# A change to a kernel

A Trainium2 kernel in raw Bass. Each change is traced through the code before it is run; then its result is given, and at the end why.

## The inputs

From the reference program:

~~~python
D_MODEL = 1024
BATCH = 1
SEQ = 1024
DEPTH = 1
DEC_BATCH = 1
DEC_SEQ = 32
PAST_LEN = 256
CHUNK = 64
D_SSM = D_MODEL // 2
SSM_GROUP_DIM = 16
SSM_GROUPS = D_SSM // SSM_GROUP_DIM
SSM_STATE = 64
D_POOL = D_MODEL // 2
POOL_WINDOWS = (2, 4, 8, 16)
POOL_GROUPS = len(POOL_WINDOWS)
POOL_GROUP_DIM = D_POOL // POOL_GROUPS
POOL_OUT_DIM = D_MODEL // POOL_GROUPS
POOL_MAXW = max(POOL_WINDOWS)
POOL_HIST = POOL_MAXW - 1
D_FF = 2816
D_IN_PROJ = D_SSM + D_POOL + 2 * D_MODEL
EPS = 1e-6
DT_MIN = 1e-3
DT_MAX = 1e-1
kernel_name = "gated_s5_pool_macaron_stream_step"
~~~

The reference program's inputs, by name, type and shape:

~~~text
x_prompt: float32 [1, 1024, 1024]
x_sample: float32 [1, 32, 1024]
state_ssm_re: float32 [1, 1, 32, 64]
state_ssm_im: float32 [1, 1, 32, 64]
cache_pool: float32 [1, 1, 15, 512]
ffn1_pre_g: float32 [1, 1024]
ffn1_w_in: float32 [1, 1024, 5632]
ffn1_w_out: float32 [1, 2816, 1024]
ffn1_post_g: float32 [1, 1024]
mix_pre_g: float32 [1, 1024]
w_in: float32 [1, 1024, 3072]
b_in: float32 [1, 3072]
ssm_lambda_re: float32 [1, 32, 64]
ssm_lambda_im: float32 [1, 32, 64]
ssm_log_step: float32 [1, 32]
ssm_b_re: float32 [1, 32, 64, 16]
ssm_b_im: float32 [1, 32, 64, 16]
ssm_c_re: float32 [1, 32, 16, 64]
ssm_c_im: float32 [1, 32, 16, 64]
ssm_d: float32 [1, 512]
ssm_w_glu: float32 [1, 512, 2048]
ssm_b_glu: float32 [1, 2048]
pool_w: float32 [1, 4, 128, 256]
pool_scale: float32 [1, 1024]
w_out: float32 [1, 1024, 1024]
mix_post_g: float32 [1, 1024]
ffn2_pre_g: float32 [1, 1024]
ffn2_w_in: float32 [1, 1024, 5632]
ffn2_w_out: float32 [1, 2816, 1024]
ffn2_post_g: float32 [1, 1024]
~~~

## The kernel

This version passes the check below. Parts that the changes do not touch are left out, as marked.

~~~python
from contextlib import ExitStack
from math import pi, sqrt
import numpy as np
import concourse.bass as bass
from concourse import mybir
F32 = mybir.dt.float32
F32R = mybir.dt.float32r
I32 = mybir.dt.int32
ACT = mybir.ActivationFunctionType
ALU = mybir.AluOpType
ds = bass.ds
P = 128
D = 1024
DT = D // P
# ... lines 15 to 17 left out
L = 8
KP, KS = SEQ // L, DEC // L
K = KP + KS
T = L * K
NB = 3
BW = T // NB
G, GC, NS = 32, 16, 64
NPAIR = G // 2
DS = 512
# ... lines 27 to 30 left out
V_PRE1, V_POST1, V_PREM, V_POSTM, V_PRE2, V_POST2, V_PSC, V_BIN, V_BGLU, V_D = 0, 8, 16, 24, 32, 40, 48, 56, 80, 96
# ... lines 32 to 36 left out
def of(f, x):
    if not isinstance(x, Along):
        return f(x)
    v = [f(x.a * k + x.b) for k in range(x.n)]
    step = v[1] - v[0]
    assert all(q - p == step for p, q in zip(v, v[1:])), v
    return v[0] if step == 0 else x.i * step + v[0]
class Plan:
    def __init__(self):
        self.unit, self.block, self.last = {}, {}, []
        self.n = 0
    def add(self, key, units, blocks_of_unit, together=False):
# ... lines 49 to 73 left out
UNITS = len(plan.last)
def layer(nc, a, outs):
    (y_prompt, y_sample, re_prompt, im_prompt, pool_prompt, re_sample, im_sample, pool_sample) = outs
    ctx = ExitStack()
    with ctx:
        def sb(name, shape, dt=F32, on=ctx):
            return on.enter_context(nc.sbuf_tensor(name, shape, dt))
        def sem(name):
            return ctx.enter_context(nc.semaphore(name))
        def scratch(name, shape):
            return nc.dram_tensor(name, shape, F32, kind="Internal").ap()
        h_dram = scratch("h_dram", (P, DT, T))
        u_dram = scratch("u_dram", (4, P, T))
# ... lines 87 to 94 stand in the diff
        rstd = sb("rstd", [P, T])
        ident = sb("ident", [P, P])
        ones = sb("ones", [P, P])
        vecs = sb("vecs", [P, P])
        ta = sb("ta", [P, 2, BW])
        tb = sb("tb", [P, 2, BW])
        std = sb("std", [P, BW])
        rpost = sb("rpost", [P, BW])
        sq = sb("sq", [P, 2, BW])
        ssum = sb("ssum", [P, 2, BW])
# ... lines 105 to 109 left out
        y_hi, y_lo, pl_hi, pl_lo = z_hi[:, 0:4], z_lo[:, 0:4], z_hi[:, 4:8], z_lo[:, 4:8]
# ... lines 111 to 121 left out
        with ExitStack() as s:
# ... lines 123 to 133 left out
            wlo = sb("wlo", [P, 2, NPAIR, 16], F32, s)
            whi = sb("whi", [P, 2, NPAIR, 8], F32, s)
            ctmp = sb("ctmp", [P, 2, NPAIR * GC], F32, s)
# ... lines 137 to 147 left out
            taps = sb("taps", [P, 2 * P], F32, s)
# ... lines 149 to 152 left out
            dst_ = sb("dst_", [P, 8], F32, s)
            bst = sb("bst", [P, 6], F32, s)
# ... lines 155 to 157 left out
            r4 = sb("r4", [P, 2, K], F32, s)
            vr = sb("vr", [P, 2, K], F32, s)
            vi = sb("vi", [P, 2, K], F32, s)
# ... lines 161 to 168 stand in the diff
            tail = sb("tail", [P, 4, 2, 16], F32, s)
        mt = [ta[:, 0, :], ta[:, 1, :], tb[:, 0, :]]
        og = [tb[:, 1, :], std[:, :], rpost[:, :]]
        prow = mtmp[0:16].rearrange("p a b c -> p (a b c)")[:, 0:2 * DS].rearrange("p (w d) -> p w d", w=2)
        bank = [ctx.enter_context(nc.psum_tensor(f"bank{i}", [P, 512], F32)) for i in range(8)]
        PA, PB, PC = bank[0:3], bank[3:6], bank[6:8]
        w_loaded = [sem(f"w_loaded{i}") for i in range(RAW_SLOTS)]
        glu_value_loaded = sem("glu_value_loaded")
        w_hi_done, w_ready, pe_block = sem("w_hi_done"), sem("w_ready"), sem("pe_block")
        const_ready, vec_loaded = sem("const_ready"), sem("vec_loaded")
        vec_mm, vec_ready = sem("vec_mm"), sem("vec_ready")
        x_loaded = [sem(f"x_loaded{i}") for i in range(9)]
        x_turned, x_dve, x_act = sem("x_turned"), sem("x_dve"), sem("x_act")
        sq_done, sum_done, stat_done, std_done, recip_done = (sem(n) for n in ("sq_done", "sum_done", "stat_done", "std_done", "recip_done"))
        zhi_done, z_ready, h_done, t_done = sem("zhi_done"), sem("z_ready"), sem("h_done"), sem("t_done")
        acc_zero, acc_done = sem("acc_zero"), sem("acc_done")
        in_free, ta_done, silu_done, h_mul, hid_hi_done, hid_ready, out_free = (
            {f: sem(f"{n}{f}") for f in (1, 2, 3)} for n in ("in_free", "ta_done", "silu_done", "h_mul", "hid_hi_done", "hid_ready", "out_free"))
        h_spilled, h_back = sem("h_spilled"), sem("h_back")
        own = {n: sem(f"{n}_step") for n in ("dve_prep", "dve_mix", "dve_pool", "act_prep", "pool_prep")}
        sp_loaded, sp_mm, sp_ev = sem("sp_loaded"), sem("sp_mm"), sem("sp_ev")
        prep_act, prep_dve = sem("prep_act"), sem("prep_dve")
        m_scaled, m_out = sem("m_scaled"), sem("m_out")
# ... lines 192 to 200 stand in the diff
        pool_free, gp_done = sem("pool_free"), sem("gp_done")
        side_loaded = [sem(f"side_loaded{i}") for i in range(2)]
        sig_m, merge_a, merge_t, merge_read = sem("sig_m"), sem("merge_a"), sem("merge_t"), sem("merge_read")
        dcol_done, y_turned, yrow_ready = sem("dcol_done"), sem("y_turned"), sem("yrow_ready")
        y_out = [sem(f"y_out{i}") for i in range(4)]
        state_out = sem("state_out")
        block = ctx.enter_context(nc.Block())
        cols = lambda b: slice(b * BW, (b + 1) * BW)
        def unit_source(key, g, q):
            if isinstance(key, tuple) and key[0] in (1, 2):
                f, what = key
                if what == "in":
                    c = of(lambda x: (2 * x + q // 2) * P + (q % 2) * DFF, g)
# ... lines 214 to 224 left out
        def load_unit(sp, key, g, q):
            name = key if isinstance(key, tuple) else (key,)
            u_of = lambda x: plan.unit[(*name, x) if key != "pool" else "pool"] + q
            slot = of(lambda x: u_of(x) % RAW_SLOTS, g)
            if isinstance(g, Along) or u_of(g) >= RAW_SLOTS:
                sp.wait_ge(w_ready, of(lambda x: u_of(x) - RAW_SLOTS + 1, g))
            src, form = unit_source(key, g, q)
            dst = w_raw[:, slot, :]
            if form == "k":
                dst = dst.rearrange("p (k n) -> p k n", k=DT)
            elif form == "g":
                dst = dst.rearrange("p (g o) -> p g o", g=4)
            elif form == "kh":
                dst = dst.rearrange("p (k h n) -> p k h n", k=4, h=2)
                sp.dma_start(dst[:, :, 0, :], src[:, :, 0, :]).then_inc(glu_value_loaded, 16)
                sp.wait_ge(glu_value_loaded, 16 * (2 * g + q + 1))
                sp.dma_start(dst[:, :, 1, :], src[:, :, 1, :]).then_inc(w_loaded[slot], 16)
                return
            sp.dma_start(dst, src).then_inc(w_loaded[slot], 16)
        def loaded_value(u):
            return 16 * (u // RAW_SLOTS + 1)
        def split_hi(act, u):
            slot = of(lambda x: x % RAW_SLOTS, u)
            out = of(lambda x: x % SPLIT_SLOTS, u)
            act.wait_ge(w_loaded[slot], of(loaded_value, u))
            if isinstance(u, Along) or u >= SPLIT_SLOTS:
                act.wait_ge(pe_block, of(lambda x: plan.last[x - SPLIT_SLOTS], u))
            nc.scalar.activation(w_hi[:, out, :], w_raw[:, slot, :], ACT.Copy).then_inc(w_hi_done, 1)
        def split_lo(dve, u):
            slot = of(lambda x: x % RAW_SLOTS, u)
            out = of(lambda x: x % SPLIT_SLOTS, u)
            dve.wait_ge(w_hi_done, of(lambda x: x + 1, u))
            nc.vector.tensor_tensor(w_lo[:, out, :], w_raw[:, slot, :], w_hi[:, out, :].bitcast(F32),
                                    ALU.subtract).then_inc(w_ready, 1)
# ... lines 259 to 267 left out
        def square(act, J, m, src):
# ... lines 269 to 271 left out
            nc.scalar.activation(sq[:, m % 2, :], src, ACT.Square).then_inc(sq_done, 1)
        def add_squares(pool, J):
            for m in range(1, DT):
# ... lines 275 to 279 left out
                nc.gpsimd.tensor_tensor(ssum[:, J % 2, :], sq[:, 0, :] if m == 1 else ssum[:, J % 2, :],
                                        sq[:, m % 2, :], ALU.add).then_inc(sum_done, 1)
        def stat(pe, J, out, free=None):
# ... lines 283 to 285 left out
            nc.tensor.matmul(out[:, 0:BW], ones[:, :], ssum[:, J % 2, :], start=True, stop=True).then_inc(stat_done, 1)
        def root(act, J, src):
# ... lines 288 to 290 left out
            nc.scalar.activation(std[:, :], src[:, 0:BW], ACT.Sqrt, bias=epsc[:, 0:1], scale=1.0 / D).then_inc(std_done, 1)
        def recip(dve, J, dst):
            dve.wait_ge(std_done, J + 1)
            nc.vector.reciprocal(dst, std[:, :]).then_inc(recip_done, 1)
        STAT_H = [PC[0], PC[1], PC[0]]
        def z_hi_part(act, stage, b, m, gain):
            if stage:
                act.wait_ge(h_done, 24 * (stage - 1) + 8 * b + m + 1)
            nc.scalar.activation(z_hi[:, m, cols(b)], xres[:, m, cols(b)], ACT.Copy,
                                 scale=vecs[:, gain + m:gain + m + 1]).then_inc(zhi_done, 1)
        def z_lo_part(dve, stage, b, m, gain):
            dve.wait_ge(zhi_done, 24 * stage + 8 * b + m + 1)
            nc.vector.scalar_tensor_tensor(z_lo[:, m, cols(b)], xres[:, m, cols(b)], vecs[:, gain + m:gain + m + 1],
                                           z_hi[:, m, cols(b)].bitcast(F32), ALU.mult, ALU.subtract).then_inc(z_ready, 1)
# ... lines 305 to 313 left out
        def residual_step(dve, stage, b, what, m):
# ... lines 315 to 319 left out
            nc.vector.scalar_tensor_tensor(ta[:, slot, :], acc[:, m, cols(b)], vecs[:, g:g + 1], rpost[:, :],
# ... lines 321 to 325 left out
            nc.vector.scalar_tensor_tensor(xres[:, m, cols(b)], ta[:, slot, :], 0.5 if stage != 2 else 1.0,
                                           xres[:, m, cols(b)], ALU.mult, ALU.add).then_inc(h_done, 1)
        def out_key(ph, g):
# ... lines 329 to 334 stand in the diff
            hs = of(lambda x: 2 * (x % 2), g)
            pe.wait_ge(w_ready, u + 2)
# ... lines 337 to 355 stand in the diff
            return {1: 1, 3: 2, 2: 3}[ph]
        def pe_last(pe, ph):
            st = stage_of(ph)
            def after(b):
                if b == 1:
                    stat(pe, job(st, "acc", 0), PA[0])
                if b == 2:
                    stat(pe, job(st, "acc", 1), PA[1])
                    stat(pe, job(st, "acc", 2), PA[2])
            pe_out(pe, ph, last_group(ph), after)
        def dve_last(dve, ph, next_units):
# ... lines 367 to 380 stand in the diff
                residual_step(dve, st, 0, *s)
            for b in (1, 2):
                recip(dve, job(st, "acc", b), rpost[:, :])
                if b == 2:
                    for u in next_units:
                        split_lo(dve, u)
# ... lines 387 to 389 left out
        def act_last(act, ph, next_units):
            st, g = stage_of(ph), last_group(ph)
            def sqa(b, m):
                act.wait_ge(out_free[ph], 24 * g + 8 * b + m + 1 + 26)
# ... lines 394 to 436 left out
        def pe_in(pe, f, g, hooks=None):
            z_all = 24 * (1 if f == 1 else 3)
            for q in range(4):
# ... lines 440 to 442 left out
                for b in range(NB):
                    out = (PA, PB)[q % 2][b][:, 0:BW]
                    if q % 2 == 0:
                        pe.wait_ge(in_free[f], of(lambda x: 3 * (2 * x + q // 2) + b + 1, g))
# ... lines 447 to 471 left out
        def dve_ffn_in(dve, f, g, before=None):
            for j, b, n in tile_blocks(g):
# ... lines 474 to 478 left out
                dve.wait_ge(pe_block, of(lambda x: plan.block[(f, "in", x)] + 6 * j + 3 + b + 1, g))
                s = (3 * j + b) % 2
                nc.vector.tensor_tensor(ta[:, s, :], PA[b][:, 0:BW], rstd[:, cols(b)], ALU.mult).then_inc(ta_done[f], 1)
                nc.vector.tensor_tensor(tb[:, s, :], PB[b][:, 0:BW], rstd[:, cols(b)], ALU.mult).then_inc(in_free[f], 1)
                dve.wait_ge(silu_done[f], n + 1)
                dve.wait_ge(in_free[f], n + 1 + 3)
# ... lines 485 to 487 left out
                nc.vector.tensor_tensor(hid_lo[:, hs, cols(b)], tb[:, s, :], hid_hi[:, hs, cols(b)].bitcast(F32),
                                        ALU.subtract).then_inc(hid_ready[f], 1)
# ... lines 490 to 494 left out
        def act_ffn_in(act, f, g, first=False, before=None):
            for j, b, n in tile_blocks(g):
# ... lines 497 to 505 left out
                if not first and j == 0 and b == 0:
                    act.wait_ge(pe_block, of(lambda x: plan.block[(f, "out", x - 2)] + 24, g))
                hs = of(lambda x: 2 * (x % 2) + j, g)
                nc.scalar.activation(hid_hi[:, hs, cols(b)], tb[:, s, :], ACT.Copy).then_inc(hid_hi_done[f], 1)
# ... lines 510 to 523 left out
        def dve_ffn(dve, f, before, next_units):
            if f == 2:
                dve.sem_inc(in_free[f], 3)
# ... lines 527 to 529 left out
            dve.sem_inc(out_free[f], 26)
# ... lines 531 to 554 left out
        def sp_ffn(sp, f, skip=0):
# ... lines 556 to 573 left out
        def vec_rows(sp):
# ... lines 575 to 580 left out
            for t in range(L):
                sp.dma_start(vrow[V_D:V_D + G, t * GC:(t + 1) * GC],
                             a["ssm_d"].rearrange("(g c) -> g c", c=GC)).then_inc(vec_loaded, 16)
# ... lines 584 to 598 left out
        def pe_start(pe):
            pe.wait_ge(const_ready, 5)
            pe.wait_ge(vec_loaded, VEC_DMAS)
            nc.tensor.transpose(PC[0][:, 0:P], vrow[:, :], ident[:, :]).then_inc(vec_mm, 1)
            F = 0
# ... lines 604 to 615 left out
        def empty_x(eng, copy, which, done):
            F = 0
            for tile in ORDER:
                for half in range(2):
                    if F % 2 == which:
                        eng.wait_ge(x_turned, F + 1)
                        src = bank[F % 6][:, :].rearrange("p (j t) -> p j t", j=4)
                        dst = xres[:, 4 * half:4 * half + 4, :]
                        if tile < 8:
                            copy(dst[:, :, tile * K:tile * K + KP], src[:, :, 0:P]).then_inc(done, 1)
# ... lines 626 to 662 left out
        class Steps:
            def __init__(self, eng, s, i=None, per=0, base=0):
                self.eng, self.s, self.i, self.per, self.base, self.n = eng, s, i, per, base, 0
            def do(self, ins):
                self.n += 1
                ins.then_inc(self.s, 1)
            def sync(self):
                if self.base + self.n > 0 or self.i is not None:
                    v = self.base + self.n
                    self.eng.wait_ge(self.s, v if self.i is None else self.i * self.per + v)
        def take(dst, src):
            return nc.vector.tensor_scalar(dst, src, 1.0, None, ALU.mult)
        def cmul(st, out, x, y, tmp, conj_x=False, neg_im=False):
# ... lines 676 to 703 left out
        def dve_prep_a(dve):
# ... lines 705 to 721 left out
            st.sync(); st.do(ts(v("t0"), v("th"), 1 / (2 * pi), MAGIC, ALU.mult, ALU.add))
            st.sync(); st.do(ts(v("n"), v("t0"), MAGIC, None, ALU.subtract))
            x = v("th")
            for c in (6.28125, 0.00193500518798828125, 3.0199159819567e-7):
                st.sync(); st.do(stt(v("r"), v("n"), -c, x, ALU.mult, ALU.add))
                x = v("r")
            st.sync(); st.do(ts(v("r"), v("r"), -3.1415925, 3.1415925, ALU.max, ALU.min))
# ... lines 729 to 734 stand in the diff
            nc.scalar.activation(v("sh"), v("r"), ACT.Sin, scale=0.5).then_inc(prep_act, 1)
        def dve_prep_b(dve, st):
            ts, stt, tt, cp = nc.vector.tensor_scalar, nc.vector.scalar_tensor_tensor, nc.vector.tensor_tensor, nc.vector.tensor_copy
            dve.wait_ge(prep_act, 2)
            st.do(tt(v("t0"), v("sh"), v("sh"), ALU.mult))
            st.sync(); st.do(ts(v("cs"), v("t0"), -2.0, 1.0, ALU.mult, ALU.add))
# ... lines 741 to 744 left out
            st.do(tt(v("t0"), lr, lr, ALU.mult))
            st.do(tt(v("t1"), li, li, ALU.mult))
# ... lines 747 to 762 left out
            def powers(tab, lo, n, by):
                st.sync()
                t = [ctmp[:, c, 0:NPAIR * n].rearrange("p (j k) -> p j k", k=n) for c in range(2)]
                cmul(st, [tab[:, c, :, by + 1 if lo else by + 1:by + 1 + n] for c in range(2)],
                     [tab[:, c, :, lo:lo + n] for c in range(2)],
                     [tab[:, c, :, by:by + 1].broadcast_to([P, NPAIR, n]) for c in range(2)], t)
# ... lines 769 to 775 left out
            x = ("cs", "sn")
            for y in (("w2r", "w2i"), ("w4r", "w4i"), ("w8r", "w8i")):
# ... lines 778 to 783 stand in the diff
                x = y
            st.sync()
            for c, n in enumerate(("w8r", "w8i")):
                st.do(cp(wlo[:, c, :, 0:1], v(n).unsqueeze(2)))
                st.do(nc.vector.memset(whi[:, c, :, 0:1], 1.0 - c))
                st.do(tt(v(("rhr", "rhi")[c]), v("m8"), sp_[:, (H0R, H0I)[c]:(H0R, H0I)[c] + 16], ALU.mult))
            def spread(tab, lo, n, by):
                st.sync()
                t = [ctmp[:, c, 0:NPAIR * n].rearrange("p (j k) -> p j k", k=n) for c in range(2)]
                cmul(st, [tab[:, c, :, by + 1:by + 1 + n] for c in range(2)],
                     [tab[:, c, :, lo:lo + n] for c in range(2)],
# ... lines 795 to 808 stand in the diff
            v0 = plan.block[("mix", 0)]
            return i * 18 + (v0 + 3 * q + b + 1)
        def pe_mix(pe):
# ... lines 812 to 814 left out
            with pe.Fori(0, 4) as i:
                for q in range(6):
                    pe.wait_ge(w_ready, i * 6 + (plan.unit[("mix", 0)] + q + 1))
                    slot = (plan.unit[("mix", 0)] + q) % SPLIT_SLOTS
                    for b in range(NB):
                        pe.wait_ge(m_scaled, i * 18 + (3 * q + b + 1))
                        for k in range(DT):
# ... lines 822 to 828 stand in the diff
                    if q in (3, 5):
                        pe_y(pe, i, q // 2 - 1)
        def pe_tables(pe, i):
            pe.wait_ge(pq_ready, i + 1)
            pe.wait_ge(e_read, i * 2 + 1)
            for c in range(2):
                for p in range(4):
                    mm = nc.tensor.transpose(PB[c][:, p * P:(p + 1) * P], pt[:, c, p].rearrange("p s c -> p (s c)"), ident[:, :])
                mm.then_inc(prep_mm, 1)
            for p in range(4):
                for c in range(2):
                    mm = nc.tensor.matmul(PB[2][32 * p:32 * p + 32, 0:P], bbst[:, c, p].rearrange("p g c -> p (g c)"),
                                          qt[:, c, p, 0:L, :].rearrange("p k c -> p (k c)"), start=(c == 0), stop=(c == 1))
            mm.then_inc(prep_mm, 1)
        def pe_states(pe, i, hf):
            if hf == 0:
                pe.wait_ge(prep_ev, i * 3 + 3)
                pe.wait_ge(ur_loaded, (i + 1) * 128)
            else:
                pe.wait_ge(e_read, i * 2 + 2)
# ... lines 849 to 854 left out
            mm.then_inc(e_mm, 1)
        def pe_y(pe, i, hf):
            if hf == 0:
                pe.wait_ge(toep_loaded, (i + 1) * 128)
            pe.wait_ge(hb_ready, i * 2 + (hf + 1))
            pe.wait_ge(y_ev, i * 2 + (hf + 1))
# ... lines 861 to 870 left out
            mm.then_inc(y_mm, 1)
        DVE_PER = 82
        def dve_mix(dve):
            tt, stt, cp = nc.vector.tensor_tensor, nc.vector.scalar_tensor_tensor, nc.vector.tensor_copy
            dve.wait_ge(h_spilled, 48)
            dve.sem_inc(m_scaled, 3)
            dve.sem_inc(e_read, 1)
            dve.sem_inc(y_ev, 1)
# ... lines 879 to 882 left out
            with dve.Fori(0, 4) as i:
                st = Steps(dve, own["dve_mix"], i, DVE_PER, 2)
                st.sync()
                pairs = lambda tab, c: tab[:, c, ds(i * 4, 4)]
                def evac(q):
                    for b in range(NB):
                        dve.wait_ge(pe_block, mix_block(i, q, b))
                        dve.wait_ge(m_out, i * 18 + (3 * q + b + 1))
                        tt(mt[b], PA[b][:, 0:BW], rstd[:, cols(b)], ALU.mult).then_inc(m_scaled, 1)
                split_lo(dve, mix_unit(i, 2))
                dve.wait_ge(y_mm, i * 2 + 1)
                shp = lambda k: [P, 4, k, GC]
                tmp = lambda k: [mtmp[:, c, :, 0:k * GC].rearrange("p j (k c) -> p j k c", c=GC) for c in range(2)]
# ... lines 896 to 910 stand in the diff
                        rows = slice(64 * h, 64 * h + 64)
# ... lines 912 to 924 stand in the diff
                cmul(st, wtv, [pairs(whi, c).unsqueeze(3).broadcast_to(w4) for c in range(2)],
                     [pairs(wlo, c).unsqueeze(2).broadcast_to(w4) for c in range(2)], tw)
                st.sync()
                st.do(cp(wt[:, :, :, KP:K], wt[:, :, :, 0:KS]))
# ... lines 929 to 936 stand in the diff
                evac(3)
                split_lo(dve, mix_unit(i, 6))
                dve_y(dve, st, i, 0)
                evac(4)
                split_lo(dve, mix_unit(i, 7))
                dve_states(dve, st, i, 1)
                evac(5)
                dve_y(dve, st, i, 1)
                assert st.n == DVE_PER, st.n
        def dve_states(dve, st, i, hf):
            tt, stt, cp = nc.vector.tensor_tensor, nc.vector.scalar_tensor_tensor, nc.vector.tensor_copy
            dve.wait_ge(e_mm, i * 2 + (hf + 1))
# ... lines 949 to 953 left out
            tt(r4[:, :, :], E[0], w[1], ALU.mult).then_inc(e_read, 1)
            dve.wait_ge(e_read, i * 2 + (hf + 2))
# ... lines 956 to 963 left out
            flat = lambda x: x.rearrange("p q k -> p (q k)")
            dd = flat(dec[:, 2 * hf:2 * hf + 2, :])
            st.do(nc.vector.tensor_tensor_scan(flat(r1[:, :, :]), dd, flat(vr[:, :, :]), 0.0, ALU.mult, ALU.add))
            st.do(nc.vector.tensor_tensor_scan(flat(r2[:, :, :]), dd, flat(vi[:, :, :]), 0.0, ALU.mult, ALU.add))
# ... lines 968 to 970 left out
            for c in range(2):
                st.do(take(hfin[:, c, ds(i * 4 + 2 * hf, 2)].unsqueeze(2), hb[:, c, :, KP:KP + 1]))
                st.do(take(hfin[:, 2 + c, ds(i * 4 + 2 * hf, 2)].unsqueeze(2), hb[:, c, :, K:K + 1]))
            st.sync()
            for c in range(2):
                st.do(take(hb[:, c, :, KP:KP + 1], sp_[:, ds(i * 4 + (2 * hf + (H0R, H0I)[c]), 2)].unsqueeze(2)))
            st.sync()
            dve.sem_inc(hb_ready, 1)
# ... lines 979 to 984 stand in the diff
                ins = stt(yv[:, j, :], ur[:, g, :], dst_[:, g:g + 1], PC[h][:, qq * K:(qq + 1) * K], ALU.mult, ALU.add)
                if j < 3:
                    st.do(ins)
            ins.then_inc(y_ev, 1)
            dve.wait_ge(y_ev, i * 2 + (hf + 2))
            st.sync()
            st.do(tt(ya[:, :, :], yv[:, :, :], yv[:, :, :], ALU.mult))
            st.sync()
            st.do(nc.vector.tensor_scalar(ya[:, :, :], ya[:, :, :], 0.044715, 1.0, ALU.mult, ALU.add))
            st.sync()
# ... lines 995 to 1008 stand in the diff
                        act.wait_ge(m_scaled, i * 18 + (3 * q + b + 1 + 3))
                        fn = ACT.Sigmoid if q > 1 else ACT.Identity
                        if q == 1:
                            nc.scalar.activation(up[:, ds(i * T + b * BW, BW)], mt[b], fn, bias=bst[:, 1:2]).then_inc(m_out, 1)
                            continue
                        n = (0, None, 1, 2, 3, 4)[q]
                        act.wait_ge(m_stored[b], i * 80 + 16 * (n + 1))
                        nc.scalar.activation(og[b], mt[b], fn, bias=bst[:, q:q + 1]).then_inc(m_out, 1)
                    for b in range(NB):
                        if q == 1:
                            continue
                        act.wait_ge(m_out, i * 18 + (3 * q + b + 1 + 3))
                        if q == 0:
                            act.dma_start(u_dram[ds(i, 1), :, cols(b)].rearrange("o p t -> p (o t)"), og[b]).then_inc(m_stored[b], 16)
                        else:
                            act.dma_start(gate_dram[ds(i * 4 + q - 2, 1), :, cols(b)].rearrange("o p t -> p (o t)"),
                                          og[b]).then_inc(m_stored[b], 16)
# ... lines 1026 to 1040 stand in the diff
                    evac(q)
                    if q in (3, 4):
                        split_hi(act, mix_unit(i, q + 3))
                    if q in (3, 5):
# ... lines 1045 to 1053 stand in the diff
                sp.wait_ge(y_ev, i * 2 + 1)
                for s in range(L):
# ... lines 1056 to 1061 stand in the diff
                                 taps_dram.rearrange("(g c) x -> c g x", c=GC)[:, :, P - GC * s:2 * P - GC * s]).then_inc(toep_loaded, 16)
            for q in range(3, 6):
                load_unit(sp, "mix", 0, q)
            with sp.Fori(0, 3) as j:
                load_unit(sp, "mix", Along(j, 3, 1, 1), 0)
# ... lines 1067 to 1073 stand in the diff
            tt, cp, ts = nc.gpsimd.tensor_tensor, nc.gpsimd.tensor_copy, nc.gpsimd.tensor_scalar
            for g in range(4):
                w = 2 << g
# ... lines 1077 to 1087 left out
                src, dst = ext, sum_a
                for level in range(g + 1):
# ... lines 1090 to 1095 left out
                    src, dst = dst, src
# ... lines 1097 to 1104 left out
                pool.sem_inc(pooled, 1)
        MIX_END = plan.block["pool"]
        def pe_after(pe):
            pe.wait_ge(tail_ready, 1)
            nc.tensor.transpose(PB[0][0:64, 0:P], hfin[:, :, :].rearrange("p a j -> p (a j)"), ident[:, :])
            for w in range(2):
                for g in range(4):
                    mm = nc.tensor.transpose(PB[1 + w][0:16, g * P:(g + 1) * P], tail[:, g, w, :], ident[:, :])
            mm.then_inc(last_mm, 1)
            pe.wait_ge(pl_ready, 4)
            u = plan.unit["pool"]
            pe.wait_ge(w_ready, u + 1)
            for m in range(DT):
                for b in range(NB):
                    n = NB * m + b
                    if n >= 2:
                        pe.wait_ge(gp_done, n - 1)
                    three(PC[n % 2][:, 0:BW], wslices(u % SPLIT_SLOTS, m * P, m * P + P),
# ... lines 1123 to 1134 stand in the diff
                if m >= 2:
                    dve.wait_ge(gp_stored[m % 2], 16 * (m // 2))
                for b in range(NB):
                    n = NB * m + b
                    dve.wait_ge(pe_block, MIX_END + n + 1)
                    nc.vector.scalar_tensor_tensor(gp_out[:, m % 2, cols(b)], PC[n % 2][:, 0:BW], vecs[:, V_PSC + m:V_PSC + m + 1],
                                                   gp_in[:, m % 2, cols(b)], ALU.mult, ALU.mult).then_inc(gp_done, 1)
        def act_after(act):
            act.wait_ge(pe_block, MIX_END)
# ... lines 1144 to 1149 stand in the diff
                nc.scalar.activation(prow[:, w, :], PB[1 + w][0:16, :], ACT.Copy).then_inc(last_ev, 1)
            split_hi(act, plan.unit["pool"] + 2)
            act.wait_ge(last_ev, 3)
            for n, out in enumerate((re_prompt, im_prompt, re_sample, im_sample)):
                act.dma_start(out.rearrange("(j g) s -> j (g s)", g=2), hfrow[16 * n:16 * n + 16, :]).then_inc(state_out, 16)
            for w, out in enumerate((pool_prompt, pool_sample)):
# ... lines 1156 to 1168 stand in the diff
            for m in range(DT + 1):
                if m < DT:
                    if m >= 2:
# ... lines 1172 to 1176 left out
            sp.wait_ge(pl_ready, 4)
# ... lines 1178 to 1192 left out
        def pe_glu(pe, g):
            for q in range(2):
                u = plan.unit[("glu", g)] + q
                m = 2 * g + q
                pe.wait_ge(w_ready, u + 1)
                for b in range(NB):
                    pe.wait_ge(in_free[3], 3 * m + b + 1)
                    for h, out in ((0, PA), (1, PB)):
                        for k in range(4):
                            c0 = (2 * k + h) * P
                            mm = three(out[b][:, 0:BW], wslices(u % SPLIT_SLOTS, c0, c0 + P),
# ... lines 1204 to 1210 stand in the diff
                pe_glu(pe, g)
                pe_out(pe, 3, g - 1)
            pe_last(pe, 3)
        def dve_glu(dve, g):
            stt, tt = nc.vector.scalar_tensor_tensor, nc.vector.tensor_tensor
            for q in range(2):
                m = 2 * g + q
                split_lo(dve, plan.unit[("glu", g)] + q + 2)
                for b in range(NB):
# ... lines 1220 to 1223 left out
                    stt(ta[:, s, :], PA[b][:, 0:BW], vecs[:, V_BGLU + m:V_BGLU + m + 1], tb[:, s, :], ALU.add, ALU.mult).then_inc(in_free[3], 1)
                    dve.wait_ge(in_free[3], n + 1 + 3)
# ... lines 1226 to 1228 left out
                    tt(tb[:, s, :], ta[:, s, :], pr, ALU.add).then_inc(h_mul[3], 1)
                    dve.wait_ge(hid_hi_done[3], n + 1)
                    hs = m % 4
                    tt(hid_lo[:, hs, cols(b)], tb[:, s, :], hid_hi[:, hs, cols(b)].bitcast(F32), ALU.subtract).then_inc(hid_ready[3], 1)
        def act_glu(act, g):
            for q in range(2):
                m = 2 * g + q
                split_hi(act, plan.unit[("glu", g)] + q + 2)
                for b in range(NB):
                    n = NB * m + b
                    s = n % 2
                    act.wait_ge(pe_block, plan.block[("glu", g)] + 3 * q + b + 1)
                    if n >= 2:
                        act.wait_ge(hid_ready[3], n - 1)
                    nc.scalar.activation(tb[:, s, :], PB[b][:, 0:BW], ACT.Sigmoid,
                                         bias=vecs[:, V_BGLU + 8 + m:V_BGLU + 9 + m]).then_inc(sig_m, 1)
# ... lines 1245 to 1252 left out
                    nc.scalar.activation(hid_hi[:, hs, cols(b)], tb[:, s, :], ACT.Copy).then_inc(hid_hi_done[3], 1)
        def dve_merge(dve, next_units):
            dve.wait_ge(acc_zero, 2)
            dve.sem_inc(in_free[3], 3)
            dve.sem_inc(out_free[3], 26)
# ... lines 1258 to 1282 left out
        def pe_end(pe):
            F = 0
            for tile in TILES:
# ... lines 1286 to 1289 left out
                for half in range(2):
# ... lines 1291 to 1293 left out
                    for j in range(4):
                        m = 4 * half + j
                        src = xres[:, m, :]
                        if tile == 8:
                            src = dcol[:, m, :]
                        else:
                            src = src[:, tile * K:tile * K + KP]
# ... lines 1301 to 1303 left out
        def act_end(act):
            F = 0
            for tile in TILES:
                rows = DEC if tile == 8 else P
                for half in range(2):
# ... lines 1309 to 1311 left out
                    nc.scalar.activation(yrow[0:rows, tile % 4, 512 * half:512 * half + 512], PB[F % 3][0:rows, :],
                                         ACT.Copy).then_inc(yrow_ready, 1)
# ... lines 1314 to 1342 left out
        def _(pool):
# ... lines 1344 to 1355 left out
            pool.wait_ge(pl_ready, 4)
# ... lines 1357 to 1385 left out
        def _(dve):
            dve.wait_ge(vec_mm, 1)
            nc.vector.tensor_copy(vecs[:, :], PC[0][:, 0:P]).then_inc(vec_ready, 1)
# ... lines 1389 to 1394 left out
            dve.sem_inc(in_free[1], 3)
# ... lines 1396 to 1398 left out
            before = lambda st: (lambda b: recip_row(dve, st, b))
# ... lines 1400 to 1413 left out
        def _(pe):
            pe_start(pe)
            pe_ffn(pe, 1)
            pe.sem_inc(y_mm, 1)
# ... lines 1418 to 1456 left out
~~~

## The check

Each version is built for the chip and then run in the instruction-level simulator with its race detector on. The run must end, and the outputs must be finite and agree with the reference within bounds. A version can fail by a data race, a semaphore race, a deadlock, NaN or inf, wrong values, a read of memory that it has not written, or a refusal by the build. The simulator fills memory that was never written with NaN and refuses most reads of bytes that still belong to an earlier tile. The race detector takes semaphore waits and drains, with what follows from them, as order. Queue order serves between TensorE's matmuls and transposes, except in the row-tile case below; on another engine it does not order a compute instruction's write after an earlier compute instruction's read, whatever the distance. It also counts as data races, when nothing orders them, two engines on one PSUM bank and 32-partition quadrant, reads included; two matmuls from different row tiles of one tiling mode into one bank and quadrant; and two Pool instructions in which different Q7 cores both read or both write the same 16 partitions, the cores being counted from each operand's start partition. A wait on an engine's compute instruction covers its earlier compute instructions. Most reads of SBUF or PSUM bytes last written under another tensor's name are refused, padding included.

## Change 1, to the kernel above

~~~diff
--- before.py
+++ after.py
@@ -87,8 +87,7 @@
         gate_dram = scratch("gate_dram", (2 * DT, P, T))
         prod_dram = scratch("prod_dram", (DT, P, T))
         taps_dram = scratch("taps_dram", (P, 2 * P))
-        yhi_dram = scratch("yhi_dram", (DS, L, K))
-        ylo_dram = scratch("ylo_dram", (DS, L, K))
+        y_dram = scratch("y_dram", (DS, L, K))
         w_raw = sb("w_raw", [P, RAW_SLOTS, WU])
         w_hi = sb("w_hi", [P, SPLIT_SLOTS, WU], F32R)
         w_lo = sb("w_lo", [P, SPLIT_SLOTS, WU], F32R)
@@ -161,8 +160,6 @@
             hb = sb("hb", [P, 2, 2, K + 1], F32, s)
             yv = sb("yv", [P, 4, K], F32, s)
             ya = sb("ya", [P, 4, K], F32, s)
-            yhs = sb("yhs", [P, 4, K], F32R, s)
-            yls = sb("yls", [P, 4, K], F32R, s)
             up = sb("up", [P, 4 * T], F32, s)
             ext = sb("ext", [P, L, K + 4], F32, s)
             sum_a = sb("sum_a", [P, L, K + 4], F32, s)
@@ -192,9 +189,10 @@
         m_stored = [sem(f"m_stored{b}") for b in range(NB)]
         pq_ready, prep_mm, prep_ev = sem("pq_ready"), sem("prep_mm"), sem("prep_ev")
         taps_stored, toep_loaded, ur_loaded = sem("taps_stored"), sem("toep_loaded"), sem("ur_loaded")
-        e_mm, e_read, hb_ready, y_mm, y_ev, gelu_in, sig_done, y_full, yhs_done, yls_done, y_stored = (
-            sem(n) for n in ("e_mm", "e_read", "hb_ready", "y_mm", "y_ev", "gelu_in", "sig_done", "y_full", "yhs_done", "yls_done", "y_stored"))
-        y_loaded, pooled, pl_hi_done, pl_ready = sem("y_loaded"), sem("pooled"), sem("pl_hi_done"), sem("pl_ready")
+        e_mm, e_read, hb_ready, y_mm, y_ev, gelu_in, sig_done, y_full, y_stored = (
+            sem(n) for n in ("e_mm", "e_read", "hb_ready", "y_mm", "y_ev", "gelu_in", "sig_done", "y_full", "y_stored"))
+        y_loaded = [sem(f"y_loaded{j}") for j in range(4)]
+        y_hi_done, y_ready, pooled, pl_hi_done, pl_ready = sem("y_hi_done"), sem("y_ready"), sem("pooled"), sem("pl_hi_done"), sem("pl_ready")
         hist_mm, hist_ev, tail_ready, last_mm, last_ev = sem("hist_mm"), sem("hist_ev"), sem("tail_ready"), sem("last_mm"), sem("last_ev")
         gp_loaded = [sem(f"gp_loaded{i}") for i in range(2)]
         gp_stored = [sem(f"gp_stored{i}") for i in range(2)]
@@ -329,6 +327,12 @@
             return (ph, "out", g) if ph != 3 else ("merge", g)
         def in_key(ph, g):
             return (ph, "in", g) if ph != 3 else ("glu", g)
+        AROUND = [PC[0], PC[1], PA[0], PB[0], PA[1], PB[1], PA[2], PB[2]]
+        def out_bank(n, last):
+            turns = 8 if last else 16
+            index = lambda k: k % 8 if k < turns else k % 2
+            before = [k for k in range(n) if index(k) == index(n)]
+            return AROUND[index(n)], before[-1] if before else None
         def pe_out(pe, ph, g, after=None):
             u = of(lambda x: plan.unit[out_key(ph, x)], g)
             s0 = of(lambda x: plan.unit[out_key(ph, x)] % SPLIT_SLOTS, g)
@@ -337,19 +341,26 @@
             for b in range(NB):
                 pe.wait_ge(hid_ready[ph], of(lambda x: 6 * x + 3 + b + 1, g))
                 for m in range(DT):
-                    pe.wait_ge(out_free[ph], of(lambda x: 24 * x + 8 * b + m + 25, g))
-                    out = PC[m % 2][:, 0:BW]
+                    n = 8 * b + m
+                    out, before = out_bank(n, bool(after))
+                    out = out[:, 0:BW]
+                    if before is not None:
+                        pe.wait_ge(out_free[ph], of(lambda x: 24 * x + before + 27, g))
+                    elif n < 2:
+                        pe.wait_ge(out_free[ph], of(lambda x: 24 * x + n + 25, g))
+                    else:
+                        pe.wait_ge(in_free[ph], of(lambda x: 3 * (2 * min(x + 1, last_group(ph)) + 1) + (n - 2) // 2 + 4, g))
                     for k in range(2):
                         mm = three(out, wslices((s0 + k) % SPLIT_SLOTS, m * P, m * P + P),
                                    (hid_hi[:, hs + k, cols(b)], hid_lo[:, hs + k, cols(b)]), k == 0, k == 1)
                     mm.then_inc(pe_block, 1)
                 if after:
                     after(b)
-        def dve_out(dve, ph, g, b, m):
+        def dve_out(dve, ph, g, b, m, last=False):
             dve.wait_ge(pe_block, of(lambda x: plan.block[out_key(ph, x)] + 8 * b + m + 1, g))
             dst = acc[:, m, cols(b)]
             dve.wait_ge(out_free[ph], of(lambda x: 24 * x + 8 * b + m + 3, g))
-            nc.vector.tensor_tensor(dst, dst, PC[m % 2][:, 0:BW], ALU.add).then_inc(out_free[ph], 1)
+            nc.vector.tensor_tensor(dst, dst, out_bank(8 * b + m, last)[0][:, 0:BW], ALU.add).then_inc(out_free[ph], 1)
         def last_group(ph):
             return (FG if ph != 3 else MG) - 1
         def stage_of(ph):
@@ -367,14 +378,14 @@
             st, g = stage_of(ph), last_group(ph)
             for b in range(2):
                 for m in range(DT):
-                    dve_out(dve, ph, g, b, m)
+                    dve_out(dve, ph, g, b, m, True)
             recip(dve, job(st, "acc", 0), rpost[:, :])
             dve.wait_ge(recip_done, job(st, "acc", 0) + 1)
             if st < 3:
                 split_lo(dve, out_unit(ph, g) + 2)
             steps = list(residual(dve, st, 0))
             for m in range(DT):
-                dve_out(dve, ph, g, 2, m)
+                dve_out(dve, ph, g, 2, m, True)
                 for s in steps[2 * m:2 * m + 2]:
                     residual_step(dve, st, 0, *s)
             for s in steps[2 * DT:]:
@@ -729,6 +740,17 @@
             st.sync()
             dve.sem_inc(prep_dve, 1)
             return st
+        def unit_modulus(st, re, im, t0, t1):
+            tt = nc.vector.tensor_tensor
+            st.sync()
+            st.do(tt(t0, re, re, ALU.mult))
+            st.do(tt(t1, im, im, ALU.mult))
+            st.sync(); st.do(tt(t0, t0, t1, ALU.add))
+            st.sync(); st.do(nc.vector.tensor_scalar(t0, t0, -0.5, 1.5, ALU.mult, ALU.add))
+            st.sync()
+            st.do(tt(re, re, t0, ALU.mult))
+            st.do(tt(im, im, t0, ALU.mult))
+            st.sync()
         def act_prep(act):
             act.wait_ge(prep_dve, 2)
             nc.scalar.activation(v("sn"), v("r"), ACT.Sin).then_inc(prep_act, 1)
@@ -778,6 +800,7 @@
                 st.sync()
                 cmul(st, (v(y[0]), v(y[1])), (v(x[0]), v(x[1])), (v(x[0]), v(x[1])), (v("t0"), v("t1")))
                 x = y
+            unit_modulus(st, v("w8r"), v("w8i"), v("t0"), v("t1"))
             x = "mag"
             for y in ("m2", "m4", "m8"):
                 st.sync(); st.do(tt(v(y), v(x), v(x), ALU.mult))
@@ -795,14 +818,15 @@
                      [tab[:, c, :, by:by + 1].broadcast_to([P, NPAIR, n]) for c in range(2)], t)
             for n in (1, 2, 4, 8):
                 spread(wlo, 0, n, n - 1)
-            st.sync()
+            flat = lambda tab, c: tab[:, c].rearrange("p j k -> p (j k)")
+            unit_modulus(st, flat(wlo, 0), flat(wlo, 1), ctmp[:, 0, :], ctmp[:, 1, :])
             for c in range(2):
                 st.do(cp(whi[:, c, :, 1:2], wlo[:, c, :, 15:16]))
             spread(whi, 1, 1, 1)
             spread(whi, 1, 1, 2)
             spread(whi, 1, 3, 3)
             spread(whi, 1, 1, 6)
-            st.sync()
+            unit_modulus(st, flat(whi, 0), flat(whi, 1), ctmp[:, 0, 0:8 * NPAIR], ctmp[:, 1, 0:8 * NPAIR])
         def mix_unit(i, q):
             return Along(i, 4, 6, plan.unit[("mix", 0)] + q)
         def mix_block(i, q, b):
@@ -822,7 +846,7 @@
                             mm = three(PA[b][:, 0:BW], wslices(slot, k * P, k * P + P),
                                        (z_hi[:, k, cols(b)], z_lo[:, k, cols(b)]), k == 0, k == DT - 1)
                         mm.then_inc(pe_block, 1)
-                    if q == 0:
+                    if q == 1:
                         pe_tables(pe, i)
                     if q in (2, 4):
                         pe_states(pe, i, q // 2 - 1)
@@ -896,15 +920,16 @@
                 per_k = lambda tab, c, k: pairs(tab, c).unsqueeze(3).broadcast_to(shp(k))
                 per_c = lambda tab, c, k: pairs(tab, c).unsqueeze(2).broadcast_to(shp(k))
                 cmul(st, (pt[:, 0], pt[:, 1]), [per_k(arev, c, L) for c in range(2)], [per_c(bb, c, L) for c in range(2)], tmp(L))
+                st.do(take(dst_[:, :], vecs[:, ds(i * 8 + V_D, 8)]))
+                st.do(take(bst[:, 0:1], vecs[:, ds(i * 1 + V_BIN, 1)]))
+                st.do(take(bst[:, 1:2], vecs[:, ds(i * 1 + (V_BIN + 4), 1)]))
+                st.do(take(bst[:, 2:6], vecs[:, ds(i * 4 + (V_BIN + 8), 4)]))
                 st.sync()
+                evac(0)
                 cmul(st, (qt[:, 0], qt[:, 1]), [per_k(apw, c, L + 1) for c in range(2)], [per_c(cc, c, L + 1) for c in range(2)],
                      tmp(L + 1), neg_im=True)
                 for c in range(2):
                     st.do(nc.vector.memset(bbst[:, c], 0.0))
-                st.do(take(dst_[:, :], vecs[:, ds(i * 8 + V_D, 8)]))
-                st.do(take(bst[:, 0:1], vecs[:, ds(i * 1 + V_BIN, 1)]))
-                st.do(take(bst[:, 1:2], vecs[:, ds(i * 1 + (V_BIN + 4), 1)]))
-                st.do(take(bst[:, 2:6], vecs[:, ds(i * 4 + (V_BIN + 8), 4)]))
                 st.sync()
                 for c in range(2):
                     for h in range(2):
@@ -912,13 +937,14 @@
                         st.do(take(bbst[rows, c, :, h, :], bb[rows, c, ds(i * 4, 4)]))
                 st.sync()
                 dve.sem_inc(pq_ready, 1)
-                evac(0)
+                split_lo(dve, mix_unit(i, 3))
+                evac(1)
                 for c in range(2):
                     dve.wait_ge(prep_mm, i * 3 + (c + 1))
                     cp(bint[:, c].rearrange("p j s -> p (j s)"), PB[c][:, :]).then_inc(prep_ev, 1)
                 dve.wait_ge(prep_mm, i * 3 + 3)
                 cp(taps[:, P:2 * P], PB[2][:, 0:P]).then_inc(prep_ev, 1)
-                split_lo(dve, mix_unit(i, 3))
+                split_lo(dve, mix_unit(i, 4))
                 w4 = [P, 4, L, 16]
                 wtv = [wt[:, c, :, 0:KP].rearrange("p j (a b) -> p j a b", b=16) for c in range(2)]
                 tw = [mtmp[:, c, :, 0:KP].rearrange("p j (a b) -> p j a b", b=16) for c in range(2)]
@@ -929,8 +955,6 @@
                 st.do(tt(dec[:, :, :], sm[:, S["m8"], ds(i * 4, 4)].unsqueeze(2).broadcast_to([P, 4, K]),
                          mask[:, :].unsqueeze(1).broadcast_to([P, 4, K]), ALU.mult))
                 st.sync()
-                evac(1)
-                split_lo(dve, mix_unit(i, 4))
                 evac(2)
                 split_lo(dve, mix_unit(i, 5))
                 dve_states(dve, st, i, 0)
@@ -979,6 +1003,7 @@
         def dve_y(dve, st, i, hf):
             tt, stt = nc.vector.tensor_tensor, nc.vector.scalar_tensor_tensor
             dve.wait_ge(y_mm, i * 2 + (hf + 2))
+            dve.wait_ge(y_stored, i * 256 + 128 * (hf + 1))
             for j in range(4):
                 qq, h = j // 2, j % 2
                 g = 4 * hf + j
@@ -995,14 +1020,11 @@
             tt(ya[:, :, :], ya[:, :, :], yv[:, :, :], ALU.mult).then_inc(gelu_in, 1)
             dve.wait_ge(sig_done, i * 2 + (hf + 1))
             tt(yv[:, :, :], yv[:, :, :], ya[:, :, :], ALU.mult).then_inc(y_full, 1)
-            dve.wait_ge(yhs_done, i * 2 + (hf + 1))
-            tt(yls[:, :, :], yv[:, :, :], yhs[:, :, :].bitcast(F32), ALU.subtract).then_inc(yls_done, 1)
         def act_mix(act):
             act.wait_ge(h_spilled, 48)
             act.sem_inc(m_out, 3)
             for b in range(NB):
                 act.sem_inc(m_stored[b], 16)
-            act.sem_inc(y_stored, 256)
             with act.Fori(0, 4) as i:
                 def evac(q):
                     for b in range(NB):
@@ -1026,15 +1048,6 @@
                 def gelu(hf):
                     act.wait_ge(gelu_in, i * 2 + (hf + 1))
                     nc.scalar.activation(ya[:, :, :], ya[:, :, :], ACT.Sigmoid, scale=2 * sqrt(2 / pi)).then_inc(sig_done, 1)
-                    act.wait_ge(y_full, i * 2 + (hf + 1))
-                    act.wait_ge(y_stored, i * 512 + 256 * (hf + 1))
-                    nc.scalar.activation(yhs[:, :, :], yv[:, :, :], ACT.Copy).then_inc(yhs_done, 1)
-                    act.wait_ge(yls_done, i * 2 + (hf + 1))
-                    act.wait_ge(yhs_done, i * 2 + (hf + 1))
-                    for dram, src in ((yhi_dram, yhs), (ylo_dram, yls)):
-                        for t in range(L):
-                            act.dma_start(dram.rearrange("(g c) t k -> c g t k", c=GC)[:, ds(i * 8 + 4 * hf, 4), t, :],
-                                          src[GC * t:GC * t + GC, :, :].bitcast(F32)).then_inc(y_stored, 16)
                 for q in range(6):
                     if q < 4:
                         split_hi(act, mix_unit(i, q + 2))
@@ -1045,9 +1058,13 @@
                         gelu(q // 2 - 1)
         def sp_mix(sp):
             sp.wait_ge(h_spilled, 48)
+            sp.sem_inc(y_stored, 128)
+            def store_y(i, hf):
+                sp.wait_ge(y_full, i * 2 + (hf + 1))
+                for t in range(L):
+                    sp.dma_start(y_dram.rearrange("(g c) t k -> c g t k", c=GC)[:, ds(i * 8 + 4 * hf, 4), t, :],
+                                 yv[GC * t:GC * t + GC, :, :]).then_inc(y_stored, 16)
             def side(i):
-                sp.wait_ge(prep_ev, i * 3 + 3)
-                sp.dma_start(taps_dram, taps[:, :]).then_inc(taps_stored, 16)
                 for b in range(NB):
                     sp.wait_ge(m_stored[b], i * 80 + 32)
                 sp.wait_ge(y_mm, i * 2 + 1)
@@ -1056,6 +1073,8 @@
                     sp.dma_start(ur[GC * s:GC * s + GC, :, :],
                                  u_dram.rearrange("j (g c) (s k) -> j s c g k", c=GC, s=L)[ds(i, 1), s]
                                  .rearrange("o c g k -> (o c) g k")).then_inc(ur_loaded, 16)
+                sp.wait_ge(prep_ev, i * 3 + 3)
+                sp.dma_start(taps_dram, taps[:, :]).then_inc(taps_stored, 16)
                 sp.wait_ge(taps_stored, i * 16 + 16)
                 for s in range(L):
                     sp.dma_start(toep[GC * s:GC * s + GC, :, :],
@@ -1067,7 +1086,13 @@
                 side(j)
                 for q in range(1, 6):
                     load_unit(sp, "mix", Along(j, 3, 1, 1), q)
+                    if q in (3, 4):
+                        store_y(j, q - 3)
             side(3)
+            load_unit(sp, "pool", 0, 0)
+            store_y(3, 0)
+            load_unit(sp, "glu", 0, 0)
+            store_y(3, 1)
         def pool_windows(pool):
             pool.wait_ge(h_spilled, 48)
             st = Steps(pool, own["pool_prep"])
@@ -1123,12 +1148,15 @@
                           (pl_hi[:, m // 2, cols(b)], pl_lo[:, m // 2, cols(b)]), True, True).then_inc(pe_block, 1)
         def dve_after(dve):
             dve.wait_ge(pooled, 4)
-            dve.wait_ge(yls_done, 8)
             dve.sem_inc(tail_ready, 1)
             for g in range(4):
                 dve.wait_ge(pl_hi_done, g + 1)
                 nc.vector.tensor_tensor(pl_lo[:, g, :], up[:, g * T:(g + 1) * T], pl_hi[:, g, :].bitcast(F32),
                                         ALU.subtract).then_inc(pl_ready, 1)
+            for j in range(4):
+                dve.wait_ge(y_hi_done, j + 1)
+                y = y_lo[:, j]
+                nc.vector.tensor_tensor(y, y.bitcast(F32), y_hi[:, j].bitcast(F32), ALU.subtract).then_inc(y_ready, 1)
             split_lo(dve, plan.unit["pool"] + 2)
             for m in range(DT):
                 dve.wait_ge(gp_loaded[m % 2], 16 * (m // 2 + 1))
@@ -1144,6 +1172,9 @@
             for g in range(4):
                 act.wait_ge(pooled, g + 1)
                 nc.scalar.activation(pl_hi[:, g, :], up[:, g * T:(g + 1) * T], ACT.Copy).then_inc(pl_hi_done, 1)
+            for j in range(4):
+                act.wait_ge(y_loaded[j], 16)
+                nc.scalar.activation(y_hi[:, j], y_lo[:, j].bitcast(F32), ACT.Copy).then_inc(y_hi_done, 1)
             act.wait_ge(last_mm, 1)
             nc.scalar.activation(hfrow[:, :], PB[0][0:64, 0:P], ACT.Copy).then_inc(last_ev, 1)
             for w in range(2):
@@ -1156,13 +1187,11 @@
                 act.dma_start(out, prow[1:16, w, :]).then_inc(state_out, 16)
             act.wait_ge(state_out, 96)
         def sp_after(sp):
-            load_unit(sp, "pool", 0, 0)
-            load_unit(sp, "glu", 0, 0)
             load_unit(sp, "glu", 0, 1)
             sp.wait_ge(pe_block, MIX_END)
-            sp.wait_ge(y_stored, 256 * 9)
-            sp.dma_start(y_hi.bitcast(F32), yhi_dram.rearrange("(j p) t k -> p j (t k)", p=P)).then_inc(y_loaded, 16)
-            sp.dma_start(y_lo.bitcast(F32), ylo_dram.rearrange("(j p) t k -> p j (t k)", p=P)).then_inc(y_loaded, 16)
+            sp.wait_ge(y_stored, 128 * 9)
+            for j in range(4):
+                sp.dma_start(y_lo[:, j].bitcast(F32), y_dram[j * P:(j + 1) * P].rearrange("p t k -> p (t k)")).then_inc(y_loaded[j], 16)
             sp.wait_ge(tail_ready, 1)
             for b in range(NB):
                 sp.wait_ge(m_stored[b], 16 * 21)
@@ -1204,7 +1233,7 @@
                                        (y_hi[:, k, cols(b)], y_lo[:, k, cols(b)]), k == 0, k == 3)
                     mm.then_inc(pe_block, 1)
         def pe_merge(pe):
-            pe.wait_ge(y_loaded, 32)
+            pe.wait_ge(y_ready, 4)
             pe.wait_ge(last_ev, 3)
             pe_glu(pe, 0)
             for g in range(1, MG):
~~~

### Trace

1. Hunks in order.
 - DRAM: `yhi_dram`/`ylo_dram` become `y_dram`.
 - SBUF: `yhs`, `yls` go (2112 B each); `up`, `ext`, `sum_a`, `tail` move down 4224 B.
 - Semaphores: `yhs_done`, `yls_done` and the single `y_loaded` go; four `y_loaded[j]`, `y_hi_done`, `y_ready` come.
 - `out_bank`/`pe_out`/`dve_out`: output tiles rotate over all eight PSUM banks; `dve_last` passes `True`.
 - `unit_modulus`: new DVE steps on `w8r/w8i`, `wlo`, `whi`.
 - `pe_mix`: `pe_tables` moves from q=0 to q=1.
 - `dve_mix`: takes of `dst_`/`bst`, `evac(0)`, `evac(1)`, `split_lo(3)`, `split_lo(4)` move.
 - `dve_y`: waits `y_stored`; the `yls` subtract goes.
 - `act_mix`: split and stores of y go. `sp_mix`: `store_y`, reordered `side`, pool and glu loads moved in.
 - `dve_after`/`act_after`/`sp_after`/`pe_merge`: y is loaded into `y_lo` and split there.

2. `out_bank(n, False)`: n=0..7 take PC0,PC1,PA0,PB0,PA1,PB1,PA2,PB2; n=8..15 the same; n=16..23 PC0/PC1. `dve.sem_inc(out_free[ph], 26)`, so tile n of group x brings the value to 24x+n+27. The wait `24 * x + before + 27` is the tile that last used the bank: n=8 waits for tile 0, n=16 for tile 8, n=18 for 16, n=23 for 21. For n<2, `24x+n+25` is tile n+22 of group x-1, the last PC user; in group 0 the seed 26 covers n=1.

3. Tiles 2..7 enter PA/PB, last written by the input products. In phase 3 `pe_glu(pe, g)` precedes `pe_out(pe, 3, g - 1)`. `in_free` is seeded 3 and rises 6 per group, so group g', j=1, block b leaves 6g'+3+b+4. The wait is 6·min(x+1,last)+3+(n-2)//2+4: exactly that evacuation, with b=(n-2)//2 matching PA[b]/PB[b]. In `dve_ffn_in` the increment sits on the PB read, after the PA read on the same engine; in `dve_glu` it sits on the PA read, which uses the sigmoid of PB. With an Along over x ≤ last-1, min(x+1,last) is linear, so `of` accepts it.

4. Does the next `pe_in` overwrite PA/PB while DVE still reads output tiles 2..15? Its printed wait is `in_free`. However n=18 had waited for tile 16, and a wait covers that engine's earlier instructions, so tiles up to 16 were read before any later TensorE instruction. The cut at 16 turns closes it.

5. Last group: `bool(after)` on PE and `True` in `dve_last` agree on 8 turns. n=0 and n=1 wait for tiles 22 and 23 of the previous group, so its PA/PB tiles are drained. n=8 waits for tile 0, n=10 for tile 8. `stat` into PA[0] comes after n=15, which waited for tile 13; PA/PB tiles 2..7 are read by then. The DVE order inside the Fori of `dve_ffn` is left out; the printed `dve_glu` has no output tile between input blocks.

6. `unit_modulus`: t0=|w|², then 1.5-0.5t0, then scaling: one Newton step to modulus 1. The w8 powers come from `cs`,`sn`, so the modulus is meant to be 1. Flat `wlo` is 16·16=256, equal to `ctmp`'s NPAIR·GC=256; `whi` is 128, the slice 8·NPAIR=128. Is every `whi` column written? 0 by memset, 1 by copy, then 2, 3, 4..6, 7. Each dependent step has a `st.sync()` before it, and the trailing sync replaces the removed one.

7. `dve_mix` count: four takes moved, none added or lost; the removed `yls` subtract was no `st.do`. 82 stands. `bst` is overwritten earlier: its last reader is Act `evac(5)` of i-1, before Act's `sig_done` of `gelu(1)`, for which DVE waited in `dve_y`. The new `bst` is synced before `evac(0)`, whose `m_scaled` releases Act. The sync also separates the reuse of `mtmp` by the `qt` product.

8. Progress in one trip: PE q0; DVE `evac(0)`; PE q1 (unit 1 split earlier) and then waits `pq_ready`, which DVE raises before `split_lo(3)`. Act reaches `split_hi(3)` after its `evac(0)`; a reused split slot could wait at most for q1, already free to run. `evac(1)` follows, PE runs tables, DVE copies raise `prep_ev`, and PE runs q2 with unit 2. `split_lo(4)` needs Act past `evac(1)`: done. `pe_tables` still waits `e_read` 2i+1, so PB is free. No cycle.

9. `side`: ur now loads before `prep_ev`. Old readers of `ur` are PE (`y_mm` ≥ 2i+1) and DVE's stt (`y_ev` ≥ 2i+1), both waited first. The `taps_dram` write follows the same `y_mm` wait, and PE had waited `toep_loaded`, so the old reads are over.

10. `y_stored`: seed 128, 8 DMAs of 16 per half. `dve_y(i,hf)` waits 256i+128(hf+1): (0,0) 128 by the seed; (0,1) 256 after store (0,0); (1,0) 384 after store (0,1); (3,1) 1024 after store 7. The next store waits `y_full`, behind that wait, so batches never overlap and each value needs every DMA. The Trainium skill's DMA page says only the full increments mean landed data; these are full. The chain also orders reuse of `ya` after the last multiply.

11. SP deadlock? In trip j, units q=1..3 of the next group load before `store_y(j,0)`. DVE's `split_lo(mix_unit(i,7))` needs next unit 1, already issued, and `dve_y(j,1)` needs only store (j,0). If the raw ring had only two slots, loading next unit 3 would wait for next unit 1, split before `dve_y(j,1)`; a bigger ring is easier. At the end pool loads before store (3,0); glu 0 follows it, and DVE needs glu 0 only after `dve_y(3,0)`, whose `y_full` frees SP.

12. After the mix: SP waits `MIX_END` and `y_stored` 1152=128·9, then fills `y_lo[:, j]`, 128 rows of 1056. z reads are over. Act copies to `y_hi` after `y_loaded[j]`; DVE subtracts in place after `y_hi_done`; PE waits `y_ready` 4, which implies both halves. Each `y_loaded[j]` has one DMA. Act's y loop does not depend on `last_mm`, and SP's loads precede its `tail_ready` wait: no cycle. The in-place F32R output reads its own addresses only.

13. Does dropping `yls_done` expose anything? `hfin` was synced inside `dve_states`, so `tail_ready` still covers it. The final SP read of `yv` is ordered before SP's loads from `y_lo` on by `y_stored`, and before Act's writes behind its `y_loaded` waits by `y_loaded`. Pool's `pool.wait_ge(pl_ready, 4)` does not imply that read is over. Whether Pool then writes bytes overlaying `yv`, or the shifted `up`/`tail`, depends on the allocations of lines 111 to 152 and the Pool lines, which are left out. In the earlier version the last DMAs from `yhs`/`yls`, placed after `ya`, ran outside `pl_ready` likewise, but their bytes differ, so this stays a residual risk.

14. Forecast: every printed count closes. The riskiest new access is `pe_in` writing PA/PB after output tiles, closed by n=18's wait for tile 16. The unseen overlay of step 13 is the main doubt, a data race if anything. A pass is expected.

Verdict before the run: it passes the check (chance of passing: 77 in 100).

### Result

The version passed the check.

## Why change 1 passed

A near version read memory that it had not written, or went out of bounds:

~~~text
RuntimeError: Attempt to read data for sbuf tensor bst (id: 62) accessed memory that's potentially conflicting with
  - acc (line 80, 
~~~

From that version to this one:

~~~diff
--- before.py
+++ after.py
@@ -921,14 +921,14 @@
                 per_c = lambda tab, c, k: pairs(tab, c).unsqueeze(2).broadcast_to(shp(k))
                 cmul(st, (pt[:, 0], pt[:, 1]), [per_k(arev, c, L) for c in range(2)], [per_c(bb, c, L) for c in range(2)], tmp(L))
+                st.do(take(dst_[:, :], vecs[:, ds(i * 8 + V_D, 8)]))
+                st.do(take(bst[:, 0:1], vecs[:, ds(i * 1 + V_BIN, 1)]))
+                st.do(take(bst[:, 1:2], vecs[:, ds(i * 1 + (V_BIN + 4), 1)]))
+                st.do(take(bst[:, 2:6], vecs[:, ds(i * 4 + (V_BIN + 8), 4)]))
+                st.sync()
                 evac(0)
-                st.sync()
                 cmul(st, (qt[:, 0], qt[:, 1]), [per_k(apw, c, L + 1) for c in range(2)], [per_c(cc, c, L + 1) for c in range(2)],
                      tmp(L + 1), neg_im=True)
                 for c in range(2):
                     st.do(nc.vector.memset(bbst[:, c], 0.0))
-                st.do(take(dst_[:, :], vecs[:, ds(i * 8 + V_D, 8)]))
-                st.do(take(bst[:, 0:1], vecs[:, ds(i * 1 + V_BIN, 1)]))
-                st.do(take(bst[:, 1:2], vecs[:, ds(i * 1 + (V_BIN + 4), 1)]))
-                st.do(take(bst[:, 2:6], vecs[:, ds(i * 4 + (V_BIN + 8), 4)]))
                 st.sync()
                 for c in range(2):
~~~

The easiest place to break is the bias table `bst`, once `evac(0)` moves to the front of the trip. DVE's `evac` ends in `tt(mt[b], ...).then_inc(m_scaled, 1)`, and Act waits only for `m_scaled` and a store before `activation(og[b], mt[b], fn, bias=bst[:, q:q+1])`. So DVE's increment must follow the writes of `bst`. In the passing version the `take` lines into `bst` come first, then `st.sync()`, then `evac(0)`; the sync waits for their completion on `own["dve_mix"]`, so `m_scaled` carries the order to Act.

The near version ran `evac(0)` first and wrote `bst` only after the `qt` product. In the first trip Act could then read `bst[:, 0:1]` before any `take`. The message names `bst` and `acc`: the bytes were last written as `acc`. The reading instruction is not named; Act's bias read of q=0 is the likely one. The check's rule on bytes last written under another name refuses it. In later trips the same order would leave the previous group's bias or a race (not run). In the kernel before the change, `evac(0)` stood after `pq_ready`, behind those takes and a sync.

The trace in hindsight. The forecast was right. Step 7 decided it: "The new `bst` is synced before `evac(0)`, whose `m_scaled` releases Act" is exactly the order that the near version lacks. Recounted: `24x+n+25` is tile n+22 of the previous group under the seed 26; `y_stored` reaches 1024 before `dve_y(3, 1)` and 1152 at the end. The pass settles step 13's overlay doubt in the simulator only; it says nothing about the chip. Steps 5 and 13 lean on left-out lines and say so. Step 14 ranked the PSUM rotation as riskiest, while the near failure came from `bst`.

To carry over. When a step that releases another engine is moved earlier, list every operand that the released instruction reads, bias columns included, and check that each was written before the release and is covered by it or by a wait, in the first trip above all.
